# A change to a kernel

A Trainium2 kernel in Tile. Each change is traced through the code before it is run; then its result is given, and at the end why.

## The inputs

From the reference program:

~~~python
D_MODEL = 1024
BATCH = 1
SEQ = 1024
DEPTH = 1
HEAD_DIM = 64
D_ATTN = D_MODEL // 2
D_RWKV = D_MODEL - D_ATTN
D_MIX = D_ATTN + D_RWKV
N_ATTN_HEADS = D_ATTN // HEAD_DIM
N_RWKV_HEADS = D_RWKV // HEAD_DIM
DILATED_BRANCHES = ((128, 1), (512, 4), (2048, 16))
Q_BLOCK = 128
LORA_DECAY = 32
LORA_AAA = 32
LORA_MV = 32
LORA_GATE = 96
D_FF = 4 * D_MODEL
NORM_EPS = 1e-6
GN_EPS = 64e-5
N_SHIFT = 3 * D_RWKV + LORA_DECAY + LORA_AAA + LORA_GATE
N_COLS_FIRST = 3 * D_ATTN + N_SHIFT
N_COLS_REST = N_COLS_FIRST + LORA_MV
kernel_name = "hybrid_dilated_attn_rwkv7_sandwich"
_drawn_inputs = setup_inputs
def setup_inputs(seed: int = 0) -> dict:
    key = jax.random.key(seed)
    ks = iter(jax.random.split(key, 40))
    f32 = jnp.float32
    nrm = lambda shape, scale: jax.random.normal(next(ks), shape, f32) * scale
    gain = lambda shape: 1.0 + nrm(shape, 0.05)
    L1 = DEPTH - 1
    return {
        "x": nrm((BATCH, SEQ, D_MODEL), 1.0),
        "norm_mix_pre": gain((DEPTH, D_MODEL)),
        "norm_mix_post": gain((DEPTH, D_MODEL)),
        "norm_ffn_pre": gain((DEPTH, D_MODEL)),
        "norm_ffn_post": gain((DEPTH, D_MODEL)),
        "w_in_first": nrm((D_MODEL, N_COLS_FIRST), D_MODEL ** -0.5),
        "w_in_rest": nrm((L1, D_MODEL, N_COLS_REST), D_MODEL ** -0.5),
        "mu_shift": jax.random.uniform(next(ks), (DEPTH, N_SHIFT), f32),
        "mu_shift_mv": jax.random.uniform(next(ks), (L1, LORA_MV), f32),
        "attn_out_gain": gain((DEPTH, D_ATTN)),
        "decay_w0": jax.random.uniform(next(ks), (DEPTH, D_RWKV), f32, -5.0, 0.0),
        "decay_up": nrm((DEPTH, LORA_DECAY, D_RWKV), 0.5 * LORA_DECAY ** -0.5),
        "aaa_a0": nrm((DEPTH, D_RWKV), 0.1),
        "aaa_up": nrm((DEPTH, LORA_AAA, D_RWKV), 0.5 * LORA_AAA ** -0.5),
        "mv_v0": nrm((L1, D_RWKV), 0.5),
        "mv_up": nrm((L1, LORA_MV, D_RWKV), 0.5 * LORA_MV ** -0.5),
        "gate_up": nrm((DEPTH, LORA_GATE, D_RWKV), LORA_GATE ** -0.5),
        "k_k": 0.85 + nrm((DEPTH, D_RWKV), 0.1),
        "k_a": 1.0 + nrm((DEPTH, D_RWKV), 0.1),
        "r_k": nrm((DEPTH, N_RWKV_HEADS, HEAD_DIM), 0.1),
        "gn_w": gain((DEPTH, D_RWKV)),
        "gn_b": nrm((DEPTH, D_RWKV), 0.02),
        "w_out": nrm((DEPTH, D_MIX, D_MODEL), D_MIX ** -0.5),
        "w_ffn_up": nrm((DEPTH, D_MODEL, D_FF), D_MODEL ** -0.5),
        "w_ffn_down": nrm((DEPTH, D_FF, D_MODEL), D_FF ** -0.5),
    }
def setup_inputs(seed=0):
    import zlib
    import numpy as np
    out = dict(_drawn_inputs(seed))
    spreads = {}
    factors = {'decay_up': 5.252, 'aaa_a0': 3.836, 'gn_w': 3.302, 'gn_b': 8.0}
    for name, (base, spread) in spreads.items():
        noise = np.random.default_rng([zlib.crc32(name.encode()), seed]).standard_normal(out[name].shape)
        drawn = base * np.exp(spread * noise) if base else spread * noise
        out[name] = __import__('jax').numpy.asarray(drawn.astype(out[name].dtype))
    for name, factor in factors.items():
        out[name] = (out[name] * factor).astype(out[name].dtype)
    return out
~~~

## The kernel

This version passes the check below. Parts that the changes do not touch are left out, as marked.

~~~python
import math
import numpy as np
import concourse.bass as bass
import concourse.tile as tile
from concourse import mybir
F32 = mybir.dt.float32
F32R = mybir.dt.float32r
I32 = mybir.dt.int32
AF = mybir.ActivationFunctionType
OP = mybir.AluOpType
AX = mybir.AxisListType
PSUM = bass.MemoryType.PSUM
DRAM = bass.MemoryType.DRAM
P = 128
S = 1024
D = 1024
KB = D // P
NH = 8
DH = 64
CH = 64
DFF = 4 * D
NORM_EPS = 1e-6
GN_EPS = 64e-5
MAGIC = 0x5F3759DF
DECAY = 0.5 * math.exp(-0.5)
NEG = 1e30
WAIT = {'mrg1.0': 26.0, 'mrg1.3': 4.0, 'mrg2.0': 15.5, 'mrg3.0': 19.5, 'vo3_1': 10.5, 'pre1.0': 9.5, 'e0': 14.5, 'mrg0.0': 29.5, 'vo0_1': 18.5, 'pre3.0': 7.0, 'ab0': 13, 'ab1': 5.0, 'norm3': 3, 'norm2': 3.5, 'vo1_0': 6, 'pre0.0': 6.5, 'vo0_0': 13.0, 'mrg1.2': 5.0, 'vo2_1': 9.5, 'pre2.0': 9.0, 'vo1_1': 6.5, 'vo2_0': 8.0, 'vo3_0': 12.0, 'mrg3.1': 3.5, 'e2': 1, 'c2.2': 1, 'pre1.3': 4, 'T4': 1, 'mrg3.3': 1, 'e4': 1.0, 'VU3': 5.5, 'c3.1': 4.0, 'c6.2': 1.5, 'EO1_1': 1, 'PE4': 5.0, 'e1.0': 2.5, 'e5': 2.5, 'pre2': 0, 'EO0_1': 2, 'e6.0': 0, 'VU7': 1.5, 'ab0.0': 1.5, 'T5': 1, 'e7': 6, 'VU1': 5, 'ab5.0': 4, 'e6': 1.0, 'c4.0': 1, 'EO4_0': 11.0, 'e5.0': 0, 'ab2.0': 2.5, 'c1.1': 2.0, 'e3': 1.5, 'EO5_1': 5, 'VU4': 7.5, 'c1.2': 1, 'ab4': 0, 'e7.0': 2.5, 'EO5_0': 2.5, 'c5.2': 1, 'c2.1': 2.5, 'T1': 5, 'ab3': 0, 'pre1': 0, 'pre2.1': 0, 'mrg2.2': 4, 'c0': 4, 'EO2_1': 3, 'e1': 0}
PRI = (300, 600, 3500, 2500)
PC_GPRE, PC_GFFN, PC_GATT, PC_MU, PC_MUL = 0, 8, 16, 20, 32
PC_W0, PC_A0, PC_KK, PC_KA, PC_RK, PC_N = 34, 38, 42, 46, 50, 54
CC_ID, CC_BONE, CC_MASK, CC_MK32, CC_MN, CC_N = 0, 128, 130, 258, 322, 386
def hybrid_kernel(tc, x, par, cst, strip, win, wup_lora, gup, gnwb, grow, wout, wup, wdown, out, dbg=None):
    nc = tc.nc
    PE, V, A, G = nc.tensor, nc.vector, nc.scalar, nc.gpsimd
    dbg = dbg or {}
    def mm(o, lhsT, rhs, start=True, stop=True):
        return PE.matmul(o, lhsT, rhs, start=start, stop=stop, skip_group_check=True)
    def mm_h(o, lhsT, rhs, start=True, stop=True):
        for s_ in range(2):
            last = mm(o[64 * s_:64 * s_ + 64], lhsT[:, 64 * s_:64 * s_ + 64], rhs, start, stop)
        return last
    def tr_h(o, src, idn):
        for s_ in range(2):
            PE.transpose(o[64 * s_:64 * s_ + 64], src[:, 64 * s_:64 * s_ + 64], idn)
    def mm3(o, lh, ll, rh, rl, start, stop):
        mm(o, lh, rh, start, False)
        mm(o, ll, rh, False, False)
        mm(o, lh, rl, False, stop)
    with (
        tc.tile_pool(name="const", bufs=1) as cp,
        tc.tile_pool(name="stage", bufs=2) as stg,
        tc.tile_pool(name="small", bufs=2) as sm,
        tc.tile_pool(name="psum", bufs=2, space=PSUM) as ps,
        tc.tile_pool(name="dram", bufs=1, space=DRAM) as dp,
        tc.tile_pool(name="top", bufs=1, side="right") as tp,
    ):
        top = tp.tile([P, 56], F32, name="top")
        nc.gpsimd.memset(top[0:1, 0:1], 0.0)
        eps = cp.tile([P, 32], F32, name="eps")[:, 0:1]
        c = cp.tile([P, CC_N], F32, name="cst")
        pr = cp.tile([P, PC_N], F32, name="par")
# ... lines 62 to 64 left out
        def rsqrt(y, xin, n, nm, tg=""):
            p = xin.shape[0]
            ti = sm.tile([P, 16], I32, name=f"rsi_{nm}", tag="rsi" + tg)[:p, :n]
            m = sm.tile([P, 16], F32, name=f"rsm_{nm}", tag="rsm" + tg)[:p, :n]
            V.tensor_scalar(ti, xin.bitcast(I32), 1, None, op0=OP.logical_shift_right)
            V.tensor_scalar(y.bitcast(I32), ti, -1, MAGIC, op0=OP.mult, op1=OP.add)
            for _ in range(3):
                V.tensor_tensor(m, y, y, OP.mult)
                V.scalar_tensor_tensor(m, m, -0.5, xin, OP.mult, OP.mult)
                V.scalar_tensor_tensor(y, m, 1.5, y, OP.add, OP.mult)
        V.memset(eps, NORM_EPS)
        eps1 = cp.tile([P, 1], F32, name="eps1")
        A.activation(eps1, eps, AF.Sqrt)
        def rstd1(y, ssum, nm):
            n = ssum.shape[1]
            sq_, v_, m = (sm.tile([P, 2], F32, name=f"r1{c_}_{nm}", tag="r1" + c_, bufs=4)[:, :n] for c_ in "svm")
            A.activation(sq_, ssum, AF.Sqrt, scale=1.0 / D, bias=eps)
            V.tensor_scalar(v_, ssum, -0.5 / D, -0.5 * NORM_EPS, op0=OP.mult, op1=OP.add)
            V.reciprocal(y, sq_)
            V.tensor_tensor(m, y, y, OP.mult)
            V.tensor_tensor(m, m, v_, OP.mult)
            V.scalar_tensor_tensor(y, m, 1.5, y, OP.add, OP.mult)
        r_d = dp.tile([S, 512], F32, name="r_d")
        a_d = dp.tile([S, 512], F32, name="a_d")
        g_d = dp.tile([S, 512], F32, name="g_d")
        x_d = dp.tile([S, D], F32, name="x_d")
        u_d = [dp.tile([P, 16 * 512], F32, name=f"u_d{i}") for i in range(7)]
        t_d = dp.tile([2, 512, S], F32, name="t_d")
        zs_d = dp.tile([24, P, S], F32, name="zs_d")
        ar_d = dp.tile([8, P, 2, 4, P], F32, name="ar_d")
        bk_d = dp.tile([8, P, 2, 4, P], F32, name="bk_d")
        qk_d = dp.tile([8, 2, P, S], F32, name="qk_d")
        v_d = dp.tile([S, 512], F32, name="v_d")
        vc_d = dp.tile([S, 512], F32, name="vc_d")
        n_d = [dp.tile([32, 4160], F32, name=f"n_d{i}") for i in range(2)]
        z_d = [dp.tile([32, 4160], F32, name=f"z_d{i}") for i in range(2)]
        zp_d = dp.tile([8, 64, 2, 4, 2, 64], F32, name="zp_d")
        left = tc.tile_pool(name="hT", bufs=1)
        hpool = left.__enter__()
        hT = hpool.tile([P, 2, KB, S], F32R, name="hT", tag="big")
        ev_ctx = tc.tile_pool(name="ev", bufs=2)
        evp = ev_ctx.__enter__()
        def gcopy(dst, src):
            G.tensor_scalar(dst, src, 1.0, 0.0, op0=OP.mult, op1=OP.add)
        def load_w(src, nm, E=nc.sync):
            raw = stg.tile([P, KB, P], F32, name=f"wr_{nm}", tag="wr", bufs=3)
            E.dma_start(raw, src)
            hi = stg.tile([P, KB, P], F32R, name=f"wh_{nm}", tag="wh")
            lo = stg.tile([P, KB, P], F32R, name=f"wl_{nm}", tag="wl")
            A.activation(hi, raw, AF.Copy)
            return raw, hi, lo
        wslab = lambda i: win[i].rearrange("p (k m) -> p k m", k=KB)
        def proj_mm(nm, hf, hi, lo):
            pz = ps.tile([P, 512], F32, name=f"z_{nm}_{hf}", tag="z")
            ts = slice(hf * 512, hf * 512 + 512)
            for k in range(KB):
                mm3(pz, hi[:, k, :], lo[:, k, :], hT[:, 0, k, ts], hT[:, 1, k, ts], k == 0, k == KB - 1)
            return pz
        def proj(nm, blk, evac):
            raw, hi, lo = load_w(wslab(blk), nm)
            V.tensor_tensor(lo, raw, hi.bitcast(F32), OP.subtract)
            for hf in range(2):
                evac(hf, proj_mm(nm, hf, hi, lo))
        l0_ctx = tc.tile_pool(name="lora0", bufs=1, side="right")
        l0 = l0_ctx.__enter__()
        mu1 = cp.tile([P, 14], F32, name="mu1")
        zl = l0.tile([P, S], F32, name="zl")
        z2 = l0.tile([32, S + 64], F32, name="z2")[:, 0:S + 1]
        with tc.tile_pool(name="xin", bufs=1, side="right") as xp:
            ss = cp.tile([P, 8], F32, name="ss0")
            rstd = cp.tile([P, 8], F32, name="rstd0")
            xs = {}
            def load_x(t):
                xs[t] = xp.tile([P, D], F32, name=f"x{t}")
                nc.sync.dma_start(xs[t], x[t * P:(t + 1) * P, :])
            def stat_x(u):
                for t in (2 * u, 2 * u + 1):
                    sq = xp.tile([P, D], mybir.dt.bfloat16, name=f"xsq{t}", tag="sq")
                    A.activation(sq, xs[t], AF.Square, accum_out=ss[:, t:t + 1])
                rstd1(rstd[:, 2 * u:2 * u + 2], ss[:, 2 * u:2 * u + 2], f"x{u}")
                for t in (2 * u, 2 * u + 1):
                    V.tensor_scalar(xs[t], xs[t], rstd[:, t:t + 1], None, op0=OP.mult)
            def turn_x(u):
                tt = slice(u * 256, u * 256 + 256)
                for q in range(4):
                    tag = "wwabcyww"[4 * (u % 2) + q]
                    pt = ps.tile([P, 2, 256], F32, name=f"xT{u}_{q}", tag=tag, bufs=2 if tag == "w" else 1)
# ... lines 152 to 159 left out
            def shift_evac(dst, pz, hf, mu, mu_1, carry, o=0):
                A.activation(dst[:, o:o + 512], pz, AF.Copy, scale=mu_1)
                if hf == 0:
                    V.tensor_scalar(carry, pz[:, 511:512], mu, None, op0=OP.mult)
                else:
                    V.tensor_tensor(dst[:, o:o + 1], dst[:, o:o + 1], carry, OP.add)
                V.scalar_tensor_tensor(dst[:, o + 1:o + 512], pz[:, 0:511], mu, dst[:, o + 1:o + 512], OP.mult, OP.add)
# ... lines 167 to 180 left out
            cl = sm.tile([P, 1], F32, name="carl", tag="carry")
            V.memset(z2[:, 0:1], 0.0)
            def low1(hf):
                shift_evac(zl, proj_mm("L1", hf, hi1, lo1), hf, pr[:, PC_MUL:PC_MUL + 1], mu1[:, 12:13], cl, hf * 512)
            def low2(hf):
                pz = ps.tile([P, 512], F32, name=f"z_L2_{hf}", tag="z")
                ts = slice(hf * 512, hf * 512 + 512)
                for k in range(KB):
                    for q in range(2):
                        mm(pz, hi2[:, k, :], hT[:, q, k, ts], k == 0 and q == 0, k == KB - 1 and q == 1)
                zt = xp.tile([32, 512], F32, name=f"zt{hf}", tag="zt")
                A.activation(zt, pz[32:64, :], AF.Copy)
                V.tensor_tensor(z2[:, 1 + hf * 512:513 + hf * 512], pz[0:32, :], zt, OP.add)
            pz = ps.tile([P, 512], F32, name="z_L1_0", tag="z")
            def low1_0(u):
                ts = slice(u * 256, u * 256 + 256)
                for k in range(KB):
                    mm3(pz[:, ts], hi1[:, k, :], lo1[:, k, :], hT[:, 0, k, ts], hT[:, 1, k, ts], k == 0, k == KB - 1)
# ... lines 199 to 212 left out
            scanm = l0.tile([P, S], F32, name="scanm")
            G.memset(scanm, 1.0)
            G.memset(scanm[:, 0:S:64], 0.0)
            lur = l0.tile([P, 2, 512], F32, name="lur")
            for r in range(4):
                nc.sync.dma_start(lur[32 * r:32 * r + 32], wup_lora)
            luh = l0.tile([P, 2, 512], F32R, name="luh")
            LU = l0.tile([P, 2, 512], F32R, name="LU")
# ... lines 221 to 223 left out
            zero = l0.tile([P, 576], F32, name="zero")[:, 0:520]
# ... lines 225 to 229 left out
            TW = l0.tile([P, S], F32R, name="TW")
            TA = l0.tile([P, S], F32R, name="TA")
            th = l0.tile([32, S], F32, name="th")
            xa0 = l0.tile([32, S], F32, name="xa0")
# ... lines 234 to 241 left out
        w0h = cp.tile([P, 8], F32, name="w0h")
        V.tensor_scalar(w0h, pr[:, PC_W0:PC_W0 + 8], 0.5, None, op0=OP.mult)
        ka2 = cp.tile([P, 8], F32, name="ka2")
# ... lines 245 to 247 left out
        mk32 = cp.tile([P, 64], I32, name="mk32")
        V.tensor_copy(mk32, c[:, CC_MK32:CC_MK32 + 64])
        lp_ctx = tc.tile_pool(name="lora", bufs=1, side="right")
        lp = lp_ctx.__enter__()
        tr_ctx = tc.tile_pool(name="tr", bufs=1)
        trp = tr_ctx.__enter__()
        ghl = trp.tile([P, 4, 512], F32R, name="ghl", tag="TR1")
        gh, gl = ghl[:, 0], ghl[:, 1]
        gr = lp.tile([P, 512], F32, name="gr")
# ... lines 257 to 259 left out
        sgs = trp.tile([P, 2, S], F32R, name="sgs", tag="TR0")
        sgh, sgl = sgs[:, 0], sgs[:, 1]
        def lora():
            out_ = []
            sg = lp.tile([P, S], F32, name="sg")
# ... lines 265 to 275 left out
            for b in range(4):
                for q, T_ in ((0, TW), (1, TA)):
                    tl2 = lp.tile([P, S], F32, name=f"tl{b}_{q}", tag="tl2", bufs=2)
                    for hf in range(2):
                        pw = ps.tile([P, 512], F32, name=f"pw_{b}_{q}_{hf}", tag="w")
                        mm(pw, LU[:, q, b * P:(b + 1) * P], T_[:, hf * 512:hf * 512 + 512])
                        A.activation(tl2[:, hf * 512:hf * 512 + 512], pw, AF.Tanh, scale=0.5, bias=w0h[:, 4 * q + b:4 * q + b + 1])
                    if q == 0:
                        V.tensor_scalar(tl2, tl2, 1.0, None, op0=OP.add)
                        cm = lp.tile([P, S], F32, name=f"cm{b}", tag="cm")
# ... lines 286 to 293 left out
        def gate():
            for t in range(8):
                pg = ps.tile([P, 512], F32, name=f"g{t}", tag="w")
                tt = slice(t * P, (t + 1) * P)
                mm3(pg, sgh[:, tt], sgl[:, tt], gh, gl, True, True)
                go = evp.tile([P, 512], F32, name=f"go{t}", tag="ev", bufs=4)
                A.activation(go, pg, AF.Copy)
                nc.scalar.dma_start(g_d[t * P:(t + 1) * P, :], go)
                yield 0.7, 0.7
        def d_full(d, h):
            v = d[h * 16:h * 16 + 16]
            return bass.AP(tensor=v.tensor, offset=v.offset, ap=[[64, 64], [4160, 16], [1, 64]])
        def d_blk(d):
            v = d[0:32]
            return bass.AP(tensor=v.tensor, offset=v.offset, ap=[[1040, P], [64, 16], [1, 16]])
        R = {}
        own = (slice(0, 64), slice(64, 128))
# ... lines 311 to 314 left out
        def t5(name, tag, bufs=1):
            return R["p"].tile([P, 512], F32, name=name, tag=tag, bufs=bufs)
        def bank(name, tag, shape=(P, 8, 64), bufs=1):
            return ps.tile(list(shape), F32, name=name, tag=tag, bufs=bufs)
        def norms(p):
# ... lines 320 to 326 left out
            n1 = sm.tile([P, 16], F32, name=f"n1_{p}", tag="n1")
            n2 = N2[p] = sm.tile([P, 16], F32, name=f"n2_{p}", tag="n2")
# ... lines 329 to 331 left out
        def load_pair(p):
            IN[p] = [R["p"].tile([P, 4, 512], F32, name=f"in{p}_{f}", tag="T1", bufs=2) for f in range(2)]
            for f in range(2):
                for i in range(2):
                    nc.sync.dma_start(IN[p][f][:, i], t_d[i, p * P:(p + 1) * P, 512 * f:512 * f + 512])
            yield 0.0, 0.0
        def pre_pair(p):
# ... lines 339 to 349 left out
            N = Ns[p] = R["p"].tile([P, 16, 64], F32, name=f"N{p}", tag="N", bufs=2)
            AB, Pts = [], []
            for f in range(2):
                k_, cum, tha, r_ = T[f]
                Pt = R["p"].tile([P, 576], F32, name=f"P{p}_{f}", tag=("P", "gw0")[f])[:, 0:520].rearrange("p (a b) -> p a b", b=65)
# ... lines 355 to 358 left out
            for f in range(2):
# ... lines 360 to 363 left out
                ar = R["p"].tile([P, 8, 2, 64], F32, name=f"ar{p}_{f}", tag="HV", bufs=2)
                bk = R["p"].tile([P, 8, 2, 64], F32, name=f"bk{p}_{f}", tag=("AR", "K3")[f])
# ... lines 366 to 401 left out
        def subst(p):
            nd, zd = n_d[p % 2], z_d[p % 2]
            Gp, Zp = (R["p"].tile([P, 320], F32, name=f"{nm}{p}", tag=nm)[:, 0:272] for nm in ("G", "Zt"))
# ... lines 405 to 410 left out
            tmp = R["p"].tile([P, 512], F32, name=f"tmp{p}", tag="HX")
# ... lines 412 to 417 left out
            tm = sm.tile([P, 12, 8], F32, name=f"tm{p}", tag="tm", bufs=1)[:, 0:8]
# ... lines 419 to 428 left out
        def merge(p):
            N, zd = Ns.pop(p), z_d[p % 2]
            t16 = lambda nm, tag, bufs=1: R["p"].tile([P, 16, 64], F32, name=f"{nm}{p}", tag=tag, bufs=bufs)
            Z, X, W = t16("Z", "Z"), t16("X", "VU"), t16("W", "Zq", 2)
# ... lines 433 to 471 left out
        def unit_ld(n):
            if n in (2, 4, 6):
                ar, k3 = (R["p"].tile([P, 16, 64], F32, name=f"{nm}{n}", tag="N", bufs=2).rearrange("p (c q s) m -> p c q s m", c=2, q=4)
                          for nm in ("AR", "K3"))
            else:
                ar, k3 = (R["p"].tile([P, 2, 4, 2, 64], F32, name=f"{nm}{n}", tag=nm) for nm in ("AR", "K3"))
            fm = lambda t: t.rearrange("p c q s m -> p (c q s m)")
            nc.sync.dma_start(fm(ar), ar_d[n].rearrange("n c q m -> n (c q m)"))
            nc.sync.dma_start(fm(k3), bk_d[n].rearrange("n c q m -> n (c q m)"))
            IN[n] = (ar, k3)
            yield 0.0, 3.5
        def unit_zl(n):
            ZP[n] = R["p"].tile([64, 16, 64], F32, name=f"Zp{n}", tag="Zq", bufs=2)
            nc.sync.dma_start(fl(ZP[n]), zp_d[n].rearrange("r c q h m -> r (c q h m)"))
            yield 0.0, 3.5
        def unit_ab(n, st):
            sm2 = lambda t: t.rearrange("p s m -> p (s m)")
            ar, k3 = IN.pop(n)
            T1 = R["p"].tile([P, 2, 4, 2, 2, 64], F32, name=f"T1_{n}", tag="T1", bufs=2)
# ... lines 491 to 514 left out
        def unit_e(n, st):
            T2 = R["TR"][n % 2]
            Zp = ZP.pop(n)
            for c_ in range(2):
                E = bank(f"E{n}_{c_}", "ab"[c_], (P, 4, 128))
                for i in range(8):
                    mm(E[own[i % 2], i // 2], Zp[:, 8 * c_ + i], T2[lo, c_, i // 2, i % 2].rearrange("p s m -> p (s m)"))
                for h in range(2):
                    A.activation(T2[lo, c_, :, h].rearrange("p q s m -> p q (s m)"), E[own[h]], AF.Copy, scale=-0.5)
                yield 0.9, 2.0, f"E{n}_{c_}", ((f"P{n}", WAIT.get(f"PE{n}", 3.5)),)
        def unit_hv(n):
            HVs[n] = R["p"].tile([P, 2, 8, 64], F32, name=f"HV{n}", tag="HV", bufs=2)
            for c_ in range(2):
                nc.sync.dma_start(fl(HVs[n][hi, c_]), vc_d[n * P + 64 * c_:n * P + 64 * c_ + 64, :])
            if n == 0:
                G.memset(HVs[0][lo, 0], 0.0)
            yield 0.0, 0.0
        def unit_vu(n):
            VUs[n] = R["p"].tile([P, 2, 8, 64], F32, name=f"VU{n}", tag=("VU", "Z")[n % 2])
            for c_ in range(2):
                nc.sync.dma_start(fl(VUs[n][hi, c_]), vc_d[n * P + 64 * c_:n * P + 64 * c_ + 64, :])
            yield 0.0, 0.0
        def unit_c(n):
            T1, T2 = st.pop(n)
            HV = HVs[n]
            Y = Ys[n] = t5(f"Y{n}", "Y", 2)
            for c_ in range(2):
                O = bank(f"O{n}_{c_}", "cy"[c_])
# ... lines 543 to 551 left out
                VU = VUs[n]
# ... lines 553 to 562 left out
        def unit_g(n):
            if n == 0:
                R["gwb"] = [R["p"].tile([P, 512], F32, name=f"gw{q}", tag=f"gw{q}") for q in range(2)]
# ... lines 566 to 572 left out
            Y = Ys.pop(n)
            ysq = t5(f"ysq{n}", "ysq")
            A.activation(ysq, Y, AF.Square)
            vr = sm.tile([P, 8], F32, name=f"vr{n}", tag="vr")
            rs = sm.tile([P, 8], F32, name=f"rs{n}", tag="rs")
# ... lines 578 to 589 left out
        def v_out(p, hf):
# ... lines 591 to 594 left out
            mv = sm.tile([P, 8], F32, name=f"mv{p}_{hf}", tag="mv")
            V.tensor_reduce(mv, pv, axis=AX.X, op=OP.add)
            V.tensor_scalar(mv, mv, 1.0 / DH, None, op0=OP.mult)
            vt = evp.tile([P, 512], F32, name=f"vt{p}_{hf}", tag="ev", bufs=4)
            vc = evp.tile([P, 512], F32, name=f"vc{p}_{hf}", tag="ev", bufs=4)
# ... lines 600 to 606 left out
        def proj_spill(nm, i, shift):
            last = [None]
            def ev(hf, pz):
                hs_ = slice(hf * 512, hf * 512 + 512)
                if 12 <= i < 20:
                    sc = -0.125 if i < 16 else 1.0
                    zh, zl_ = (evp.tile([P, 512], F32R, name=f"ev{c_}_{nm}_{hf}", tag="ev", bufs=4) for c_ in "hl")
# ... lines 614 to 618 left out
                zt_ = evp.tile([P, 512], F32, name=f"ev_{nm}_{hf}", tag="ev" if i >= 8 else "kr", bufs=4 if i >= 8 else 8)
                if shift:
                    if hf == 0:
                        last[0] = sm.tile([P, 1], F32, name=f"car_{nm}", tag="carry")
# ... lines 623 to 632 left out
        def slabs(todo, done):
            def pick():
                j = next((j for j, t in enumerate(todo) if t[3] is None or t[3] in done), None)
                if j is None:
                    return None
                u = todo.pop(j)
                raw, hi_, lo_ = load_w(wslab(2 + u[1]), u[0], A)
                for q in (slice(0, 4), slice(4, 8)):
                    V.tensor_tensor(lo_[:, q], raw[:, q], hi_[:, q].bitcast(F32), OP.subtract)
                return u, hi_, lo_
            nxt = None
            while todo or nxt:
# ... lines 645 to 651 left out
                for hf in range(2):
                    pz = ps.tile([P, 512], F32, name=f"z_{nm}_{hf}", tag="z")
# ... lines 654 to 660 left out
        def drive(todo, jobs):
# ... lines 662 to 665 left out
            while jobs or live:
# ... lines 667 to 688 left out
                else:
                    step = next(z, None)
                    if step is None:
                        now = min(max([e[0]] + [done[x] + d for x, d in e[4]]) for e in live if all(x in done for x, d in e[4]))
                    else:
                        now += step[0]
                        for nm in step[1]:
                            done[nm] = now
            return z
        def open_units():
            lp_ctx.__exit__(None, None, None)
            l0_ctx.__exit__(None, None, None)
            R["ctx"] = tc.tile_pool(name="rwkv", bufs=1, side="right")
            R["p"] = R["ctx"].__enter__()
            R["PcL"] = R["p"].tile([64, 16, 4, 2], F32, name="PcL")
            R["BON"] = R["p"].tile([P, 8, 4, 2], F32, name="BON")
            yield 0.0, 0.0
        def open_tr():
            R["TR"] = [trp.tile([P, 2, 4, 2, 2, 64], F32, name=f"TR{i}", tag=f"TR{i}") for i in range(2)]
            for i in range(2):
                G.memset(R["TR"][i][hi].rearrange("p c q h s m -> p (c q h) s m")[:, :, 1, :], 0.0)
            yield 0.0, 0.0
# ... lines 711 to 729 left out
        for n in range(8):
            jobs.append((f"ld{n + 4}", lambda n=n: unit_ld(n), {0: ["pre3", "tr"], 1: ["P0"], 2: ["mrg3"], 3: ["P1"]}.get(n, [f"P{n - 2}"]), 0.0 if n else 3.0, PRI[1]))
            jobs.append((f"zl{n}", lambda n=n: unit_zl(n), [f"e{n - 2}"] if n > 1 else ["mrg3"], 0.0 if n > 1 else 3.0, PRI[1]))
            jobs.append((f"hv{n}", lambda n=n: unit_hv(n), vos + ([f"C{n - 2}"] if n > 1 else ["pre3"]), 1.0, PRI[2]))
            jobs.append((f"vu{n}", lambda n=n: unit_vu(n), vos + ([f"C{n - 2}"] if n > 1 else ["mrg3"]), 1.0, PRI[2]))
            jobs.append((f"ab{n}", lambda n=n: unit_ab(n, st), [f"ld{n + 4}"] + ([f"C{n - 2}"] if n > 1 else []), 0.0, PRI[1]))
            jobs.append((f"e{n}", lambda n=n: unit_e(n, st), [(f"h{n}", 1.0), f"zl{n}"] + ([f"e{n - 1}"] if n else []), 0.0, PRI[1]))
            jobs.append((f"c{n}", lambda n=n: unit_c(n), [(f"ab{n}", WAIT.get(f"T{n}", 5.0)), "mrg3", (f"hv{n}", 4.0)] + ([(f"C{n - 1}", WAIT.get(f"H{n}", 1.8))] if n else [])
                         + ([f"g{n - 2}"] if n > 1 else []), 0.0, PRI[2]))
            jobs.append((f"g{n}", lambda n=n: unit_g(n), [f"g{n - 1}", f"c{n - 1}"] if n else ["mrg3"], 0.0, 0))
        order = {j[0]: i for i, j in enumerate(jobs)}
        with tc.manual_schedule(engines={mybir.EngineType.PE, mybir.EngineType.SP}):
# ... lines 742 to 745 left out
        ev_ctx = tc.tile_pool(name="ev2", bufs=2)
        evp = ev_ctx.__enter__()
        w2_ctx = tc.tile_pool(name="w2", bufs=4, side="right")
        w2p = w2_ctx.__enter__()
        at_ctx = tc.tile_pool(name="attn", bufs=2, side="right")
        ap_ = at_ctx.__enter__()
        sq4 = cp.tile([P, 4, 8], F32, name="sq4")
        sa = cp.tile([P, 5, 8], F32, name="sa")[:, 0:2]
        stripT = ap_.tile([P, S], F32, name="stripT", bufs=1)
        nc.sync.dma_start(stripT, strip)
        at, sx, pts, pos, aset = {}, {}, {}, {}, {0: ap_}
        TO = [0, 4, 1, 5, 2, 6, 3, 7]
        def at_load(p):
            at[p] = QS, KH, KL = [], [], []
            for h in range(2):
                hs_ = slice(64 * h, 64 * h + 64)
                for L, nm, q, js in ((QS, "qs", p, (0, 1)), (KH, "kh", 4 + p, (0, 0)), (KL, "kl", 4 + p, (1, 1))):
                    t = aset[p % 2].tile([P, S], F32R, name=f"{nm}{p}_{h}", tag=f"{nm}{h}", bufs=1)
                    for d in range(2):
                        nc.sync.dma_start(t[own[d]].bitcast(F32), qk_d[q, js[d], hs_, :])
                    L.append(t)
        def at_vt(p):
            vT = ap_.tile([P, S], F32, name=f"vT{p}", tag="raw", bufs=1)
            nc.sync.dma_start(vT, zs_d[20 + p])
            Vt = at[p, "v"] = ap_.tile([P, 8, P], F32, name=f"Vt{p}", tag="Vt", bufs=1)
            for q in range(2):
                pt = ps.tile([P, 4, P], F32, name=f"vt{p}_{q}", tag="ca"[q], bufs=1)
                for t in range(4):
                    PE.transpose(pt[:, t], vT[:, (4 * q + t) * P:(4 * q + t + 1) * P], ident)
                A.activation(Vt[:, 4 * q:4 * q + 4, :], pt, AF.Copy)
        def at_s(p, i, h):
            QS, KH, KL = at[p]
            w = P * (i + 1)
            if (p, "den") not in at:
                at[p, "den"] = sm.tile([P, 8, 2], F32, name=f"den{p}", tag="den")
                at[p, "rden"] = sm.tile([P, 8, 2], F32, name=f"rden{p}", tag="rden")
            Sx = sx[p, i, h] = ap_.tile([P, S], F32, name=f"S{p}_{i}_{h}", tag="Sx", bufs=3)
            mn = sm.tile([P, 2], F32, name=f"mn{p}_{i}_{h}", tag="mn", bufs=4)
            nbk = 1 if w <= 512 else 2
            for k in range(nbk):
                lo, hi = 512 * k, min(w, 512 * k + 512)
                pS = ps.tile([P, 512], F32, name=f"pS{p}_{i}_{h}_{k}", tag="wz"[k] if p > 0 or TO.index(i) > 4 else "w")
                for q in range(2):
                    mm(pS[:, :hi - lo], QS[h][:, i * P:(i + 1) * P], (KH, KL)[q][h][:, lo:hi], q == 0, q == 1)
                so = S - w + lo
                V.tensor_tensor_reduce(Sx[:, lo:hi], pS[:, :hi - lo], stripT[:, so:so + hi - lo], 1.0,
                                       3e38 if k == 0 else mn[:, 0:1], OP.add, OP.min, accum_out=mn[:, k:k + 1])
            A.activation(Sx[:, :w], Sx[:, :w], AF.Exp, scale=-1.0, bias=mn[:, nbk - 1:nbk], accum_out=at[p, "den"][:, i, h:h + 1])
        def at_t(p, i, h):
            Sx = sx.pop((p, i, h))
            PT = pts[p, i, h] = ap_.tile([P, 8, P], F32, name=f"PT{p}_{i}_{h}", tag="PT", bufs=6)
            for k in range(1 if i < 4 else 2):
                nb_ = min(4, i + 1 - 4 * k)
                pt = ps.tile([P, 4, P], F32, name=f"pT{p}_{i}_{h}_{k}", tag="ac"[k], bufs=1)
                for j in range(nb_):
                    PE.transpose(pt[:, j], Sx[:, (4 * k + j) * P:(4 * k + j + 1) * P], ident)
                if k == 0:
                    A.activation(PT[:, 0:nb_], pt[:, 0:nb_], AF.Copy)
                else:
                    V.tensor_copy(PT[:, 4:4 + nb_], pt[:, 0:nb_])
        def at_v(p, i0):
            Vt = at[p, "v"]
            if i0 == 0:
                pos[p] = [ps.tile([P, 4, 2, 64], F32, name=f"po{p}_{qg}", tag="by"[qg], bufs=1) for qg in range(2)]
            for i in TO[i0:i0 + 2]:
                for h in range(2):
                    PT = pts.pop((p, i, h))
                    for j in range(i + 1):
                        mm_h(pos[p][i // 4][:, i % 4, h], PT[:, j], Vt[:, j, h * 64:h * 64 + 64], j == 0, j == i)
                if i0 == 6:
                    at_out(p, i // 4)
        def at_out(p, qg):
            po = pos[p][qg]
            rden = at[p, "rden"][:, 4 * qg:4 * qg + 4]
            V.reciprocal(rden, at[p, "den"][:, 4 * qg:4 * qg + 4])
            ao = ap_.tile([P, 4, 2, 64], F32, name=f"ao{p}_{qg}", tag="ao", bufs=1)
            V.tensor_tensor(ao.rearrange("p t h c -> p (t h) c"), po.rearrange("p t h c -> p (t h) c"),
                            rden.rearrange("p t h -> p (t h)").unsqueeze(2).to_broadcast([P, 8, 64]), OP.mult)
            nc.sync.dma_start(a_d[qg * 512:qg * 512 + 512, p * P:(p + 1) * P].rearrange("(t p) c -> p t c", p=P),
                              ao.rearrange("p t h c -> p t (h c)"))
            sqa = ap_.tile([P, 4, P], F32, name=f"sqa{p}_{qg}", tag="sqa", bufs=1)
            A.activation(sqa, ao.rearrange("p t h c -> p t (h c)"), AF.Square)
            V.tensor_reduce(sq4[:, p, 4 * qg:4 * qg + 4], sqa, axis=AX.X, op=OP.add)
        WO = {}
        def load_wo(k, pool, tag):
            raw = stg.tile([P, D], F32, name=f"wo{k}", tag="wr", bufs=3)
            nc.sync.dma_start(raw, wout[k * P:(k + 1) * P, :])
            w = WO[k] = pool.tile([P, 2, D], F32R, name=f"WO{k}", tag=tag, bufs=4)
            if k < 4:
                ga = pr[:, PC_GATT + k:PC_GATT + k + 1]
                A.activation(w[:, 0], raw, AF.Copy, scale=ga)
                V.scalar_tensor_tensor(w[:, 1], raw, ga, w[:, 0].bitcast(F32), OP.mult, OP.subtract)
            else:
                A.activation(w[:, 0], raw, AF.Copy)
                V.tensor_tensor(w[:, 1], raw, w[:, 0].bitcast(F32), OP.subtract)
        M = {}
        def open_mix():
            ev_ctx.__exit__(None, None, None)
            left.__exit__(None, None, None)
            M["tc"] = tc.tile_pool(name="tcomb", bufs=1)
            M["tp"] = M["tc"].__enter__()
            M["yc"] = tc.tile_pool(name="mixy", bufs=2)
            M["yp"] = M["yc"].__enter__()
            M["ac"] = tc.tile_pool(name="attn1", bufs=1)
            aset[1] = M["ac"].__enter__()
        BF = mybir.dt.bfloat16
        ORD = [0, 4, 1, 5, 2, 6, 3, 7]
        def half_t(t, m, g, tag):
            pt = ps.tile([P, 4, P], F32, name=f"mxt{g}{t}", tag=tag, bufs=2 if tag in "zw" else 1)
            for j in range(4):
                PE.transpose(pt[:, j], m[:, j * P:(j + 1) * P], ident)
            mx = stg.tile([P, 2, 4, P], F32R, name=f"mx{g}{t}", tag="wh" if g == "r" else "wl")
            A.activation(mx[:, 0], pt, AF.Copy)
            V.tensor_tensor(mx[:, 1], pt, mx[:, 0].bitcast(F32), OP.subtract)
            return mx
        def half_r(t, tag):
            m = w2p.tile([P, 512], F32, name=f"mr{t}", tag="mr", bufs=1)
            nc.sync.dma_start(m, r_d[t * P:(t + 1) * P, :])
            return half_t(t, m, "r", tag)
        def half_a(t, tag):
            m = M["mp"].tile([P, 512], F32, name=f"ma{t}", tag="ma")
            nc.sync.dma_start(m, a_d[t * P:(t + 1) * P, :])
            A.activation(m, m, AF.Copy, scale=sa[:, 1, t:t + 1])
            return half_t(t, m, "a", tag)
        def half_mm(t, pm, mx, k0, first, last):
            for n in range(2):
                ns = slice(n * 512, n * 512 + 512)
                for k in range(4):
                    w = WO[k0 + k]
                    mm3(pm[n], mx[:, 0, k], mx[:, 1, k], w[:, 0, ns], w[:, 1, ns], first and k == 0, last and k == 3)
        def mix_x1(t, pm, y=None):
            tt = slice(t * P, (t + 1) * P)
            xt = stg.tile([P, D], F32, name=f"xr{t}", tag="wr", bufs=3)
            nc.sync.dma_start(xt, x[tt, :])
            st = sm.tile([P, 8], F32, name=f"st{t}", tag="st", bufs=4)
            jm = mp.tile([P, D], BF, name=f"jm{t}", tag="jh", bufs=1)[:, 0:512]
            if y is None:
                y = M["yp"].tile([P, D], F32, name=f"y{t}", tag="y")
# ... lines 884 to 892 left out
            for n in range(2):
                ns = slice(n * 512, n * 512 + 512)
                V.scalar_tensor_tensor(y[:, ns], src[n], st[:, 4:5], gpM[:, ns], OP.mult, OP.mult)
            V.tensor_tensor(y, y, xt, OP.add)
            nc.sync.dma_start(x_d[tt, :], y)
            jh = mp.tile([P, D], BF, name=f"jh{t}", tag="jh", bufs=1)
            A.activation(jh, y, AF.Square, accum_out=st[:, 5:6])
            rstd1(st[:, 6:7], st[:, 5:6], f"h{t}")
            yg = mp.tile([P, D], F32, name=f"yg{t}", tag="yg")
# ... lines 902 to 904 left out
        def mix_h2(t, yg, between=None):
            h = t // 4
            qs = slice((t % 4) * P, (t % 4 + 1) * P)
            f = lambda z: z[:, :, qs]
            pt = []
            for q in range(2):
                pt.append(ps.tile([P, 4, P], F32, name=f"h2t{t}_{q}", tag="cy"[q], bufs=1))
# ... lines 912 to 919 left out
            B11, B21 = HB[0, 0].bitcast(F32), HB[1, 0].bitcast(F32)
            V.tensor_tensor(f(T1), pt[0], B11[:, 0, :, qs], OP.subtract)
            V.tensor_tensor(f(T1), f(T1), B11[:, 1, :, qs], OP.subtract)
            V.tensor_tensor(f(T2), pt[1], f(T1), OP.subtract)
            if between:
                between()
            V.tensor_tensor(HB[1, 1][:, 1, :, qs], pt[1], HB[1, 1].bitcast(F32)[:, 0, :, qs], OP.subtract)
            V.tensor_tensor(f(T3), f(T2), B11[:, 0, :, qs], OP.subtract)
            V.tensor_tensor(f(T3), f(T3), B11[:, 1, :, qs], OP.subtract)
            V.tensor_tensor(f(T4), B21[:, 0, :, qs], f(T2), OP.subtract)
            V.tensor_tensor(f(T4), B21[:, 1, :, qs], f(T4), OP.add)
        def pm_new(t, tags):
            return [ps.tile([P, 512], F32, name=f"pm{t}_{n}", tag=tags[n], bufs=2 if tags[n] in "zw" else 1) for n in range(2)]
# ... lines 933 to 935 left out
        def r_ahead(i, keep):
# ... lines 937 to 939 left out
            for n in range(2):
                ns = slice(n * 512, n * 512 + 512)
                for k in range(4):
                    w = WO[4 + k]
                    mm3(pm[n], rx[i][:, 0, k], rx[i][:, 1, k], w[:, 0, ns], w[:, 1, ns], k == 0, not keep and k == 3)
                    yield
            rx.pop(i)
# ... lines 947 to 949 left out
            part[i] = M["yp"].tile([P, D], F32, name=f"y{ORD[i]}", tag="y")
# ... lines 951 to 953 left out
        LEAD = 28
        WOM = {17: 4, 19: 5, 33: 6, 35: 7, 37: 0, 49: 1, 51: 2, 53: 3}
        for _ in range(LEAD):
            next(rest, None)
        hi_pri = lambda: tc.high_priority(offset=PRI[3])
        step = lambda m: (m // 16, TO[m % 16 // 2], m % 2)
        with hi_pri():
            at_load(0)
            at_s(*step(0))
            at_s(*step(1))
        for m in range(64):
            p, h = m // 16, m % 2
            i = m % 16 // 2
            with hi_pri():
                if m + 2 < 64:
                    at_s(*step(m + 2))
                at_t(*step(m))
                if h == 1 and i % 2 == 0 and m > 1:
                    at_v(*((p, i - 2) if i else (p - 1, 6)))
                if h == 1 and i == 0:
                    at_vt(p)
                if m == 17 or m == 33:
                    at_load(p + 1)
            if m < 7:
# ... lines 978 to 984 left out
            if m in WOM:
                k = WOM[m]
                load_wo(k, w2p if k > 3 else M["tp"], "w2" if k > 3 else "woA")
            for i_, m0 in ((0, 39), (1, 48)):
                if m0 <= m < m0 + 9:
# ... lines 990 to 997 left out
        for _ in ahead[2]:
# ... lines 999 to 1001 left out
        mix_ctx = tc.tile_pool(name="mix", bufs=2)
        mp = M["mp"] = mix_ctx.__enter__()
        gpM = mp.tile([P, D], F32, name="gpM", bufs=1)
        nc.sync.dma_start(gpM, grow[1:2, :].to_broadcast([P, D]))
        gF = mp.tile([P, D], F32, name="gF", bufs=1)
# ... lines 1007 to 1013 left out
        h2_ctx = tc.tile_pool(name="h2", bufs=1, side="right")
        h2p = h2_ctx.__enter__()
        HB = {(q, h): h2p.tile([P, 2, 4, 512], F32R, name=f"HB{q}{h}") for q, h in ((0, 0), (1, 0), (1, 1))}
        T2, T1, T3, T4 = (h2p.tile([P, 4, 512], F32, name=f"T{k}", tag="T", bufs=5) for k in (2, 1, 3, 4))
# ... lines 1018 to 1035 left out
        NPR = 16
        XT, YT, ZT = "zzww", "ab", "cy"
        op2 = lambda w, o: tuple((w[q] if isinstance(w, list) else w[:, q])[:, o * 512:o * 512 + 512].rearrange("p (k m) -> p k m", k=4) for q in range(2))
        def bank(nm, tag):
            return ps.tile([P, 512], F32, name=nm, tag=tag, bufs=2 if tag in "zw" else 1)
        def split_w(raw, nm, E=V, pool=None):
            w = (pool or w2p).tile([P, 2, D], F32R, name=f"wo{nm}", tag="w2" if pool is None else "wx", bufs=4 if pool is None else 3)
            n = raw.shape[1]
            A.activation(w[:, 0, 0:n], raw, AF.Copy)
            E.tensor_tensor(w[:, 1, 0:n], raw, w[:, 0, 0:n].bitcast(F32), OP.subtract)
            return w
        def up_raw(cb, nm):
            raw = stg.tile([P, D], F32, name=f"wr_up{nm}", tag="wr", bufs=3)
            nc.sync.dma_start(raw, wup[cb])
            return raw
        def up_rest(j, r1, r2):
            s21 = stg.tile([P, D], F32, name=f"s21_{j}", tag="wh")
            s34 = stg.tile([P, D], F32, name=f"s34_{j}", tag="wl")
            h = (slice(0, 512), slice(512, 1024))
            V.tensor_tensor(s21[:, h[1]], r2[:, h[0]], r2[:, h[1]], OP.add)
            V.tensor_tensor(s21[:, h[0]], s21[:, h[1]], r1[:, h[0]], OP.subtract)
            w2_ = split_w(s21, f"2_{j}")
            V.tensor_tensor(s34[:, h[0]], r1[:, h[0]], r2[:, h[0]], OP.subtract)
            V.tensor_tensor(s34[:, h[1]], r1[:, h[1]], s21[:, h[0]], OP.subtract)
            w3_ = split_w(s34, f"3_{j}")
            w4_ = split_w(r2[:, h[1]], f"4_{j}")
            return op2(w2_, 0), op2(w2_, 1), op2(w3_, 0), op2(w3_, 1), op2(w4_, 0)
        def prod(pz, a, b, start):
            for k in range(4):
                mm3(pz, a[0][:, k], a[1][:, k], b[0][:, k], b[1][:, k], start and k == 0, k == 3)
        HQ = {k: (v[:, 0], v[:, 1]) for k, v in HB.items()}
        XB, s1s, c11 = {}, {}, {}
        def up_first(j, w):
            XB[j] = bank(f"X{j}", XT[j % 4])
            prod(XB[j], op2(w, 0), HQ[0, 0], True)
            y = bank(f"Y{j}", "w" if j == 2 else YT[j % 2])
            prod(y, op2(w, 1), HQ[1, 0], True)
            s1s[j] = y
# ... lines 1074 to 1079 left out
        TS = {k: [t] for k, t in ((2, T2), (1, T1), (3, T3), (4, T4))}
        early_, late = slice(0, 384), slice(384, 512)
        for k, v in TS.items():
            v.append(tp.tile([P, 4, 512], F32R, name=f"T{k}h", tag="woA", bufs=4))
            A.activation(v[1][:, :, early_], v[0][:, :, early_], AF.Copy)
        def t_low(k, qs, E):
            raw, hi, lo = TS[k]
            E.tensor_tensor(lo[:, :, qs], raw[:, :, qs], hi.bitcast(F32)[:, :, qs], OP.subtract)
        new_low = lambda k: TS[k].append(h2p.tile([P, 4, 512], F32R, name=f"T{k}l", tag="T", bufs=5))
# ... lines 1089 to 1093 left out
        W1[2] = [stg.tile([P, D], F32R, name=f"w12{q}", tag=("wh", "wl")[q]) for q in range(2)]
        A.activation(W1[2][0], raw, AF.Copy)
        V.tensor_tensor(W1[2][1], raw, W1[2][0].bitcast(F32), OP.subtract)
        def t2_late():
            A.activation(TS[2][1][:, :, late], T2[:, :, late], AF.Copy)
            t_low(2, late, V)
# ... lines 1100 to 1105 left out
        HT = {k: v[1:] for k, v in TS.items()}
# ... lines 1107 to 1110 left out
        with tc.tile_pool(name="ffn", bufs=1) as fp:
            def evac(nm, src, add=None):
                u = fp.tile([P, 512], F32, name=f"u{nm}", tag="uq", bufs=8)
                r = fp.tile([P, 512], F32, name=f"r{nm}", tag="r", bufs=2)
                if add is not None:
                    V.tensor_tensor(u, src, add, OP.add)
                    src = u
                A.activation(r, src, AF.Relu)
                V.scalar_tensor_tensor(u, src, 0.0, r, OP.max, OP.mult)
                return u
            def keep(nm, src):
                s = fp.tile([P, 512], F32, name=nm, tag="cp", bufs=3)
                A.activation(s, src, AF.Copy)
                return s
            def spill(i, j, t):
                nc.sync.dma_start(u_d[i][:, j * 512:j * 512 + 512], t)
            def first_out(j):
                s1 = keep(f"s1_{j}", XB[j])
                return evac(f"11_{j}", s1s[j], s1)
            def up_last(j, ws, c11):
                X = XB[j]
                s2, s1, s3, s4, a22 = ws
                prod(X, s2, HT[2], False)
                Z = bank(f"Z{j}", ZT[j % 2])
# ... lines 1135 to 1144 left out
                S = [fp.tile([P, 512], F32, name=f"S{k}_{j}", tag="uq", bufs=8) for k in (1, 2, 3, 4)]
# ... lines 1146 to 1174 left out
        with tc.tile_pool(name="ffd", bufs=1) as fp:
            gpF = fp.tile([P, D], F32, name="gpF")
            E1, E2, E3 = ([fp.tile([P, 512], F32, name=f"E{k}_{q}") for q in range(4)] for k in (1, 2, 3))
            st = fp.tile([P, 8, 8], F32, name="stF")
            TK1, TK2 = ([fp.tile([P, 2, 512], F32, name=f"TK{k}_{g}") for g in range(8)] for k in (1, 2))
            def wq(nm, F_, Dh, g, r=None, tag="wh"):
                if r is None:
                    r = stg.tile([P, 2, 512], F32, name=nm, tag=tag)
                nc.sync.dma_start(r, wd4[:, 2 * g:2 * g + 2, F_, Dh * 512:Dh * 512 + 512])
                return r
# ... lines 1185 to 1212 left out
            def group(i, g):
                ur = stg.tile([P, D], F32, name=f"ur{i}_{g}", tag="wr", bufs=3)
                nc.sync.dma_start(ur, u_d[i][:, g * 1024:g * 1024 + 1024])
                wr = w_raw(i, g).rearrange("p a b -> p (a b)")
                return split_w(ur, f"u{i}_{g}"), split_w(wr, f"w{i}_{g}", pool=None if i == 0 and g < 2 else fp)
            def down(pb, i, gs, start, last):
                ops = [group(i, g) for g in gs]
                for q in range(4):
                    for g, (u, w) in zip(gs, ops):
                        for j in range(2):
                            us = slice(j * 512 + q * P, j * 512 + (q + 1) * P)
                            js = slice(j * 512, j * 512 + 512)
                            mm3(pb[q], u[:, 0, us], u[:, 1, us], w[:, 0, js], w[:, 1, js],
                                start and g == 0 and j == 0, g == 7 and j == 1)
            def square(src, t, n):
                jk = fp.tile([P, 512], mybir.dt.bfloat16, name=f"jf{t}_{n}", tag="jf", bufs=1)
                A.activation(jk, src, AF.Square, accum_out=st[:, t, n:n + 1])
            def load_x1(t):
                xt = fp.tile([P, D], F32, name=f"xf{t}", tag="xf", bufs=4)
                nc.sync.dma_start(xt, x_d[t * P:(t + 1) * P, :])
                return xt
            def final(t, c, xt):
                V.tensor_tensor(st[:, t, 2:3], st[:, t, 0:1], st[:, t, 1:2], OP.add)
                rstd1(st[:, t, 3:4], st[:, t, 2:3], f"f{t}")
                for n in range(2):
                    ns = slice(n * 512, n * 512 + 512)
                    V.scalar_tensor_tensor(xt[:, ns], c[n], st[:, t, 3:4], xt[:, ns], OP.mult, OP.add)
                    nc.sync.dma_start(out[t * P:(t + 1) * P, ns], xt[:, ns])
            gn = (gpF[:, 0:512], gpF[:, 512:1024])
            XB_ = [bank(f"dX{q}", "zzab"[q]) for q in range(4)]
            YB_ = [bank(f"dY{q}", "wwcy"[q]) for q in range(4)]
            for s, (i, bx) in enumerate(((0, "X"), (1, "Y"), (2, "X"), (3, "Z"), (4, "X"), (5, "Z"), (6, "X"))):
                if i == 1:
                    nc.sync.dma_start(gpF, grow[3:4, :].to_broadcast([P, D]))
                if i == 3:
                    YB_ = [bank(f"dZ{q}", "wwcy"[q]) for q in range(4)]
# ... lines 1249 to 1281 left out
def host_layout(inp):
# ... lines 1283 to 1309 left out
    cst[:, CC_MK32:CC_MK32 + 64] = np.tile(m32, (2, 1))
    cst[:, CC_MN:CC_MN + 64] = np.tile((s_ < t_) * -0.5, (2, 1))
# ... lines 1312 to 1317 left out
    blocks = [tile_w(w[:, 3072:3200]), tile_w(np.tile(w[:, 3200:3232], (1, 4))), tile_w(w[:, 1536:3072]), tile_w(w[:, :1536])]
# ... lines 1319 to 1327 left out
_INS = ["x", "par", "cst", "strip", "win", "wup_lora", "gup", "gnwb", "grow", "wout", "wup", "wdown"]
def kernel(**inputs):
# ... lines 1330 to 1334 left out
    for name in _INS:
        a = np.ascontiguousarray(t[name])
        arrays[f"in_{name}_dram"] = a
        args.append(nc.dram_tensor(f"in_{name}_dram", a.shape, mybir.dt.from_np(a.dtype), kind="ExternalInput").ap())
    args.append(nc.dram_tensor("out_0_dram", (S, D), F32, kind="ExternalOutput").ap())
# ... lines 1340 to 1344 left out
~~~

## The check

Each version is built for the chip and then run in the instruction-level simulator with its race detector on. The run must end, and the outputs must be finite and agree with the reference within bounds. A version can fail by a data race, a semaphore race, a deadlock, NaN or inf, wrong values, a read of memory that it has not written, or a refusal by the build. The simulator fills memory that was never written with NaN and refuses most reads of bytes that still belong to an earlier tile. Tile gives a tile its slot at its first write; tiles of one tag take their slots in the order in which the code first writes them, while other ready work may be reordered; a deadlock over slots is found when the kernel is built. The race detector takes semaphore waits and drains, with what follows from them, as order. Queue order serves between TensorE's matmuls and transposes, except in the row-tile case below; on another engine it does not order a compute instruction's write after an earlier compute instruction's read, whatever the distance. It also counts as data races, when nothing orders them, two engines on one PSUM bank and 32-partition quadrant, reads included; two matmuls from different row tiles of one tiling mode into one bank and quadrant; and two Pool instructions in which different Q7 cores both read or both write the same 16 partitions, the cores being counted from each operand's start partition. A wait on an engine's compute instruction covers its earlier compute instructions. Most reads of SBUF or PSUM bytes last written under another tensor's name are refused, padding included.

## Change 1, to the kernel above

~~~diff
--- before.py
+++ after.py
@@ -754,16 +754,19 @@
         stripT = ap_.tile([P, S], F32, name="stripT", bufs=1)
         nc.sync.dma_start(stripT, strip)
         at, sx, pts, pos, aset = {}, {}, {}, {}, {0: ap_}
-        TO = [0, 4, 1, 5, 2, 6, 3, 7]
+        TOS = [[0, 1, 4, 2, 5, 3, 6, 7]] + [[0, 4, 1, 5, 2, 6, 3, 7]] * 3
         def at_load(p):
             at[p] = QS, KH, KL = [], [], []
             for h in range(2):
-                hs_ = slice(64 * h, 64 * h + 64)
                 for L, nm, q, js in ((QS, "qs", p, (0, 1)), (KH, "kh", 4 + p, (0, 0)), (KL, "kl", 4 + p, (1, 1))):
                     t = aset[p % 2].tile([P, S], F32R, name=f"{nm}{p}_{h}", tag=f"{nm}{h}", bufs=1)
-                    for d in range(2):
-                        nc.sync.dma_start(t[own[d]].bitcast(F32), qk_d[q, js[d], hs_, :])
                     L.append(t)
+            for cs in (slice(0, S),) if p else (slice(0, 512), slice(512, S)):
+                for h in range(2):
+                    hs_ = slice(64 * h, 64 * h + 64)
+                    for L, q, js in ((QS, p, (0, 1)), (KH, 4 + p, (0, 0)), (KL, 4 + p, (1, 1))):
+                        for d in range(2):
+                            (G if h and not p else nc.sync).dma_start(L[h][own[d], cs].bitcast(F32), qk_d[q, js[d], hs_, cs])
         def at_vt(p):
             vT = ap_.tile([P, S], F32, name=f"vT{p}", tag="raw", bufs=1)
             nc.sync.dma_start(vT, zs_d[20 + p])
@@ -784,7 +787,7 @@
             nbk = 1 if w <= 512 else 2
             for k in range(nbk):
                 lo, hi = 512 * k, min(w, 512 * k + 512)
-                pS = ps.tile([P, 512], F32, name=f"pS{p}_{i}_{h}_{k}", tag="wz"[k] if p > 0 or TO.index(i) > 4 else "w")
+                pS = ps.tile([P, 512], F32, name=f"pS{p}_{i}_{h}_{k}", tag="wz"[k] if p > 0 or TOS[0].index(i) > 4 else "w")
                 for q in range(2):
                     mm(pS[:, :hi - lo], QS[h][:, i * P:(i + 1) * P], (KH, KL)[q][h][:, lo:hi], q == 0, q == 1)
                 so = S - w + lo
@@ -807,7 +810,7 @@
             Vt = at[p, "v"]
             if i0 == 0:
                 pos[p] = [ps.tile([P, 4, 2, 64], F32, name=f"po{p}_{qg}", tag="by"[qg], bufs=1) for qg in range(2)]
-            for i in TO[i0:i0 + 2]:
+            for i in TOS[p][i0:i0 + 2]:
                 for h in range(2):
                     PT = pts.pop((p, i, h))
                     for j in range(i + 1):
@@ -956,7 +959,7 @@
         for _ in range(LEAD):
             next(rest, None)
         hi_pri = lambda: tc.high_priority(offset=PRI[3])
-        step = lambda m: (m // 16, TO[m % 16 // 2], m % 2)
+        step = lambda m: (m // 16, TOS[m // 16][m % 16 // 2], m % 2)
         with hi_pri():
             at_load(0)
             at_s(*step(0))
~~~

### Trace

**Step 1. The hunks.**
- Hunk 1a: `TO` becomes `TOS`. Pair 0 visits query blocks in the order 0,1,4,2,5,3,6,7; pairs 1 to 3 keep 0,4,1,5,2,6,3,7.
- Hunk 1b: `at_load` creates the six tiles (tags qs0, kh0, kl0, qs1, kh1, kl1, bufs=1, [128,1024] F32R) first and loads them afterwards. For p=0 the loads are split into column halves, 24 DMAs, and those of h=1 go to `G`. Source `qk_d`.
- Hunk 2: the PSUM tag of `pS` uses `TOS[0].index(i) > 4`; tags w and z.
- Hunk 3: `at_v` takes its blocks from `TOS[p]`; touches `pts`, tag PT (bufs=6), `pos` (tags b, y), `at_out`.
- Hunk 4: `step` reads `TOS[m // 16]`.

**Step 2. Coverage of the loads.** For p=0, `cs` is 0:512 then 512:1024, `d` gives partitions 0:64 and 64:128. Each tile gets four DMAs of [64,512], which cover all 128 × 1024 elements once. Source `qk_d[q, js[d], hs_, cs]` is also [64,512]. The expression `(slice(0, S),) if p else (...)` gives one full slice for p>0, so 12 DMAs of [64,1024] as before. `L[h]` is the tile appended for head h, so `QS[1]` receives rows 64:128 of `qk_d`. The bytes equal those of the earlier version. First-write order is qs0, kh0, kl0, qs1, kh1, kl1, each its own tag, so no slot waits on another of the six.

**Step 3. Are the GpSimd DMAs legal?** Destination `.bitcast(F32)` in SBUF, source F32 in DRAM: no cast, no transpose, no PSUM. The Trainium skill, "DMA: Bandwidth & Descriptors", states that plain copies may be issued from GpSimd through software descriptors. Each moves 64 contiguous runs of 2 KiB, a small descriptor count. These 12 are the only GpSimd DMAs in the printed lines.

Do they fall under the rule on two Pool instructions whose Q7 cores touch the same 16 partitions? The bytes are moved by the DMA engines, not by the cores' compute path. Their destinations start at partition 0 or 64, and the d=0 and d=1 writes touch disjoint partitions. The two halves of one partition range start at the same partition and touch disjoint columns. The printed Pool neighbours (`memset` of `TR`, `HVs[0]`) write other tiles.

**Step 4. Are the loads ordered against writers and readers?** The same page warns that queue order does not order DMAs, only the completion semaphore does. `qk_d` is a pool tile, so Tile puts a wait between its writer and these reads on either queue; the writer lies in `proj_spill`, which is left out. Readers: `mm(pS..., QS[h][:, i*P:(i+1)*P], (KH, KL)[q][h][:, lo:hi])`. For i=0: columns 0:128. For i=1: QS 128:256, keys 0:256, first half only. For i=4 (third in order): QS 512:640, keys 0:512 and 512:640, which needs the second half. All 24 DMAs are traced in `at_load(0)` before `at_s(*step(0))`, so each read follows its write in trace order and gets a tracked wait. The next writer of the slots, `at_load(2)` at m=17, follows `at_s(*step(15))` traced at m=13, and waits for the release of the pair 0 tiles.

**Step 5. PT slots and the keys of `pts`, pair 0.** `at_t(*step(m))` creates one PT per trip. `at_v` runs when h=1, i even, m>1.
- m=0..5: PT for blocks 0,0,1,1,4,4, six live of `bufs=6`. At m=5 `at_v(0, 0)` pops `TOS[0][0:2]` = blocks 0, 1, both present; two remain.
- m=6..9: blocks 2,2,5,5, six live; `at_v(0, 2)` pops 4, 2.
- m=10..13: blocks 3,3,6,6; `at_v(0, 4)` pops 5, 3.
- m=14..17: 7,7 and pair 1's 0,0; `at_v(0, 6)` pops 6, 7, using `TOS[0]` since it is called with `p - 1`.

The peak stays six, and every pop finds its key. Sx (bufs=3): `at_s(m+2)` is traced before `at_t(m)`, three live, independent of block order.

**Step 6. `at_out` at i0 == 6.** The line is `if i0 == 6: at_out(p, i // 4)` inside the loop over i. Old order: `TO[6:8]` = 3, 7, giving qg = 0 then 1. New order for p=0: `TOS[0][6:8]` = 6, 7, giving 6 // 4 = 1 and 7 // 4 = 1. So `at_out(0, 1)` is called twice and `at_out(0, 0)` never.

**Step 7. The first call, after block 6.** `V.reciprocal(rden, den[:, 4:8])`: den for block 7 was written by `at_s` at steps 14 and 15, traced at m=12 and 13, so it is valid. Next, `V.tensor_tensor(ao, po, rden)` reads all of `pos[0][1]`, [128,4,2,64] fp32, one 2 KiB bank under tag y. Written so far: block 4 (index 0, m=9), block 5 (index 1, m=13), block 6 (index 2, just now). Index 3, columns 384:512, is written by block 7's `mm_h`, traced only after this read; Tile orders that write after the read. Those columns were last written under an earlier tile of tag y, for example `O{n}_1` (`"cy"[c_]`) in `unit_c`, partly left out, or were never written. The stated rule refuses most reads of bytes last written under another tensor's name, and this VectorE read is an ordinary one. This holds on every schedule.

**Step 8. What follows from the missing `at_out(0, 0)`.** `a_d[0:512, 0:128]` is never written, and `half_a` reads `a_d[t*P:(t+1)*P, :]` for t=0..3. `sq4[:, 0, 0:4]` is never written either. Both are later unwritten reads. Could slots deadlock at build? `pos[0][0]` (tag b) has writers only; its release depends on its accessors, the last being block 3 at m=13, so `pos[1][0]` at m=21 gets the slot. `ao` and `sqa` (bufs=1) are still created twice per pair, each with its readers. No cycle arises here.

**Step 9. The `pS` tags.** For p=0, index > 4 selects blocks 3, 6, 7 (old: 6, 3, 7), steps 10 to 15 in both versions. Blocks 4 and 5 use both w slots, as they did before. The first z use moves from block 6 at step 10 to step 12, later than before, which eases pressure on z. Each `pS` is read by its `tensor_tensor_reduce` directly after its two matmuls, so the slot frees without waiting on a later tile. The interleaved matmuls into the z tiles of `rest` are left out.

**Step 10. Weighing.** The loads close in steps 2 to 4, the slots in steps 5, 8 and 9. The certain fault is the call `at_out(0, 1)` after block 6: the VectorE read of `po0_1` columns 384:512 before block 7 writes them. It comes first, at m=17. The unwritten `sq4` and `a_d` regions come later. The forecast is a refused read of memory not written under its tile's name.

Verdict before the run: it reads memory that it has not written, or goes out of bounds (chance of passing: 2 in 100).

### Result

The version read memory that it had not written, or went out of bounds.

~~~text
RuntimeError: Attempt to read data for psum tensor po0_1_5355 (id: 250) accessed memory that's potentially conflicting with
  - O7_1_4910 (line 318, 
~~~

## Trying a fix

Steps 6 and 7 found it: `po0_1_5355` (id 250) is read before block 7 writes columns 384:512, where bytes of `O7_1_4910` (line 318; message cut there) remain. The repair must emit each `at_out` once, after its group's last block: 3 or 7 in both orders.

~~~diff
--- before.py
+++ after.py
@@ -816,5 +816,5 @@
                     for j in range(i + 1):
                         mm_h(pos[p][i // 4][:, i % 4, h], PT[:, j], Vt[:, j, h * 64:h * 64 + 64], j == 0, j == i)
-                if i0 == 6:
+                if i % 4 == 3:
                     at_out(p, i // 4)
         def at_out(p, qg):
~~~

Pair 0 now calls `at_out(0, 0)` after block 3 at m=13 and `at_out(0, 1)` after block 7 at m=17, with all four columns blocks and denominators written. This also fills `sq4` and `a_d`. Pairs 1 to 3 keep their calls. Tile counts and space stay the same; the remaining risk is a race around the new GpSimd loads, or an ordering in left-out lines that the first fault hid. Chance of passing: 88 in 100.

The patched version passed the check.

The run confirms that `i % 4 == 3` cures the fault: each group is read out once, after its last block. The patch keeps the new order, the split loads and the GpSimd queue, and writes no wait by hand; pairs 1 to 3 emit the same calls as before. No hunk was tested alone, and the patched version was not run on a chip. The printed lines show no other place to mend.

## Why change 1 failed

The rule comes from the check: most reads of SBUF or PSUM bytes last written under another tensor's name are refused. `if i0 == 6` assumed that the last two blocks of the order each finish a different group. `TO[6:8]` = 3, 7 met that, which protected these lines before the change.

In the failing version a chip would be harmed. The later `at_out(0, 1)` recomputes group 1, but `a_d[0:512, 0:128]` and `sq4[:, 0, 0:4]` are never written in the printed lines, so rows 0 to 511 would use stale data (not run).

The trace in hindsight. Steps 6 and 7 decided it, and step 7 had proposed the kind of earlier tile from the partly left-out `unit_c`. Step 9's count holds on recount: block 3 has w = 512, so k = 0 and tag w only, and the first z use moves with block 6 from step 10 to step 12. Step 4 rested on the unprinted writer of `qk_d`, step 9 on the unprinted `rest`. The first run settled the GpSimd loads only up to the point where it stopped; the patched version keeps them and passed, so the check found no fault in their legality or ordering, and no slot deadlock.

To carry over. When a visiting order is permuted, evaluate every call keyed on position in that order, such as `if i0 == 6: at_out(p, i // 4)`. Confirm that each group is read out exactly once and only after its last block is written.
